# A change to a kernel

A Trainium2 kernel in raw Bass. Each change is traced through the code before it is run; then its result is given, and at the end why.

## The inputs

From the reference program:

~~~python
D_MODEL = 1024
BATCH = 1
SEQ = 512
DEPTH = 1
DEC_BATCH = 8
DEC_SEQ = 8
PAST_LEN = 1024
PAGE_SIZE = 128
POOL_WIDTH = D_MODEL // 2
POOL_WINDOWS = (2, 4, 8, 16)
POOL_GROUPS = len(POOL_WINDOWS)
POOL_GROUP_WIDTH = POOL_WIDTH // POOL_GROUPS
POOL_STATE = max(POOL_WINDOWS) - 1
HEAD_DIM = 64
N_HEADS = (D_MODEL - POOL_WIDTH) // HEAD_DIM
N_KV = 2
REP = N_HEADS // N_KV
NSA_WIDTH = N_HEADS * HEAD_DIM
KV_WIDTH = N_KV * HEAD_DIM
L_CMP = 32
STRIDE = 16
L_SEL = 64
TOP_N = 16
WINDOW = 512
N_BUCKETS = 32
MAX_DIST = 128
D_FF = ((8 * D_MODEL // 3 + 127) // 128) * 128
IN_WIDTH = POOL_WIDTH + NSA_WIDTH + 6 * KV_WIDTH + 3 * N_HEADS
ALPHA = (2.0 * DEPTH) ** 0.25
BETA = (8.0 * DEPTH) ** -0.25
Q_BLOCK = 64
LN_EPS = 1e-5
NEG = -1e30
kernel_name = "hymba_pool_nsa_macaron_decode_step"
~~~

The reference program's inputs, by name, type and shape:

~~~text
x_prompt: float32 [1, 512, 1024]
x_sample: float32 [8, 8, 1024]
c_prompt: float32 [1, 1024]
c_sample: float32 [8, 1024]
cache_k_cmp: float32 [1, 80, 128, 2, 64]
cache_v_cmp: float32 [1, 80, 128, 2, 64]
cache_k_slc: float32 [1, 80, 128, 2, 64]
cache_v_slc: float32 [1, 80, 128, 2, 64]
page_table: int32 [8, 8]
state_k_win: float32 [1, 8, 512, 2, 64]
state_v_win: float32 [1, 8, 512, 2, 64]
state_pool: float32 [1, 8, 15, 512]
w_ada: float32 [1, 1024, 9216]
b_ada: float32 [1, 9216]
ln_gain: float32 [1, 3, 1024]
ln_bias: float32 [1, 3, 1024]
w_ffn1_in: float32 [1, 1024, 5632]
w_ffn1_out: float32 [1, 2816, 1024]
w_ffn2_in: float32 [1, 1024, 5632]
w_ffn2_out: float32 [1, 2816, 1024]
w_in: float32 [1, 1024, 1816]
w_phi_k1: float32 [1, 2048, 64]
w_phi_k2: float32 [1, 64, 64]
w_phi_v1: float32 [1, 2048, 64]
w_phi_v2: float32 [1, 64, 64]
cmp_pos: float32 [1, 32, 64]
w_pool: float32 [1, 4, 128, 128]
pool_scale: float32 [1, 512]
w_out: float32 [1, 1024, 1024]
rel_bias: float32 [8, 32]
~~~

## The kernel

This version passes the check below. Parts that the changes do not touch are left out, as marked.

~~~python
from contextlib import ExitStack
import numpy as np
import concourse.bass as bass
from concourse import mybir
F32 = mybir.dt.float32
F32R = mybir.dt.float32r
I32 = mybir.dt.int32
ALU = mybir.AluOpType
ACT = mybir.ActivationFunctionType
AX = mybir.AxisListType
P = 128
D = 1024
KT = D // P
TP = 512
NB = 8
NI = 8
TS = NB * NI
T = TP + TS
HT = T // 2
NC = 1 + NB
FF = 2816
FT = FF // P
NH, NG, REP, DH = 8, 2, 4, 64
PAST, PAGE = 1024, 128
NPG = PAST // PAGE
WIN = 512
LC, STR = 32, 16
CP = (TP - LC) // STR + 1
CS = (PAST - LC) // STR + 1
# ... lines 30 to 42 left out
WCH = KT * P
OUTK = (8, 7, 7)
# ... lines 45 to 47 left out
CH0, SL0 = {}, {}
_c, _s = 0, [0, 0]
for _n, _k, _a, _b in PHASES:
    CH0[_n], SL0[_n] = _c, tuple(_s)
# ... lines 52 to 55 left out
SHIFT = (0, 24, 48)
SCALE = (8, 32, 56)
GATE = (16, 40, 64)
ACOL = 256
ADA_PRE, ADA_IN, ADA_OUT = 8, FT, 36 - 8 - FT
# ... lines 61 to 66 left out
def build(nc, x_prompt, x_sample, c_prompt, c_sample, cache_k_cmp, cache_v_cmp, cache_k_slc, cache_v_slc,
# ... lines 68 to 72 left out
    ds = bass.ds
    with ExitStack() as ctx:
# ... lines 75 to 78 left out
        XT = sb("XT", [P, KT, T])
        RAW = sb("RAW", [P, 2, WCH])
        WH = sb("WH", [P, 2, WCH], F32R)
        WL = sb("WL", [P, 2, WCH], F32R)
        AW = sb("AW", [P, 2, WCH])
        ADA = sb("ADA", [P, 72, NC])
        PV = sb("PV", [P, PV_N])
        CT = sb("CT", [P, KT, 32])
        SEL = sb("SEL", [P, NC])
# ... lines 88 to 90 left out
        IX = sb("IX", [1, NB * NPG], I32)
        T2 = sb("T2", [P, 2, T])
        RSUM = sb("RSUM", [P, P])
        COV = sb("COV", [P, NBLK])
        JV = sb("JV", [P, NBLK - 3])
# ... lines 96 to 101 stand in the diff
        HH = sb("HH", [P, FT, T], F32R, over)
        HL = sb("HL", [P, FT, T], F32R, over)
        over.close()
        AR2N, AR1N = 2 * KT * T, 2 * FT * T
        AR2 = sb("AR2", [P, AR2N])
        AR1 = sb("AR1", [P, AR1N])
        def carve(ar, size, sizes):
            at, out = 0, {}
            for name, n in sizes:
                out[name] = ar[:, at:at + n]
                at += n
# ... lines 113 to 121 stand in the diff
        BTD = nc.dram_tensor("bt_dram", [NH, BTW], F32, kind="Internal").ap()
        BWD = nc.dram_tensor("bw_dram", [NH, BWW], F32, kind="Internal").ap()
        raw_full = [sem("raw_full0"), sem("raw_full1")]
        hi_done = sem("hi_done")
        split_done = sem("split_done")
        chunk_mm = sem("chunk_mm")
        slot_free = [sem("slot_free0"), sem("slot_free1")]
        ada_full = [sem("ada_full0"), sem("ada_full1")]
        apre_full = [sem(f"apre_full{n}") for n in range(ADA_PRE)]
        ada_mm = sem("ada_mm")
        ada_s = sem("ada_s")
        ada_sum = sem("ada_sum")
# ... lines 134 to 145 left out
        x_t = sem("x_t")
# ... lines 147 to 162 left out
        u_split = sem("u_split")
# ... lines 164 to 173 left out
        def load_chunk(sp, n, slot, parts):
            sp.wait_ge(split_done, n + 1)
            for dst, src in parts:
                sp.dma_start(dst, src).then_inc(raw_full[slot], 16)
# ... lines 178 to 180 left out
        for ph, k, _a2, _b2 in PHASES:
            if k:
                RF0[ph] = tuple(tot)
                for j in range(k):
                    tot[(CH0[ph] + j) % 2] += 16 * DMAS[ph]
        def landed(ph, slot, k):
            return RF0[ph][slot] + 16 * DMAS[ph] * (k + 1)
        def hi(act, n, slot, full):
            act.wait_ge(raw_full[slot], full)
            act.wait_ge(chunk_mm, n + 1)
            nc.scalar.activation(WH[:, slot, :], RAW[:, slot, :], ACT.Copy).then_inc(hi_done, 1)
        def lo(dve, n, slot):
# ... lines 193 to 206 stand in the diff
                                                  R[:, k, h * HT:(h + 1) * HT], start=(k == 0 and q == 0),
# ... lines 208 to 213 stand in the diff
                if made is not None:
                    pe.wait_ge(u_split, made + k + 1)
                for q, (W, R) in enumerate(((WH, RH), (WH, RL), (WL, RH))):
                    for h in range(2):
                        mm = nc.tensor.matmul(ps[:, 2 * uslot + h, 0:HT], W[:, wslot, k * P:(k + 1) * P],
                                              R[:, k0 + k, h * HT:(h + 1) * HT],
                                              start=(first and k == 0 and q == 0),
                                              stop=(last and k == nk - 1 and q == 2))
            mm.then_inc(chunk_mm, 1)
        def next_chunk(ph, j):
# ... lines 224 to 229 left out
        def split_args(ph, j, it=None, per=0):
            n = CH0[ph] + j
            slot = n % 2
            k = (j - (slot - CH0[ph]) % 2) // 2
            full = landed(ph, slot, k)
            if it is not None:
                n = n + it * per
                full = full + it * (16 * DMAS[ph] * (per // 2))
            return n, slot, full
        AFTER = ("ffn1_in", "w_in", "ffn2_in")
        UCNT = (0, 1, 3)
        def mod_dve(m, i):
            buf = T2[:, m % 2, :]
            if m >= 2:
                nc.vector.wait_ge(u_split, KT * UCNT[i] + m - 1)
# ... lines 245 to 248 left out
            sc = ADA[:, SCALE[i] + m, 1:NC].unsqueeze(2).to_broadcast([P, NB, NI])
# ... lines 250 to 252 left out
            nc.vector.tensor_tensor(us, us, sh, ALU.add).then_inc(u32_ready, 1)
        def mod_lo(dve, m, i):
            dve.wait_ge(uh_done, KT * UCNT[i] + m + 1)
            nc.vector.tensor_tensor(UL[:, m, :], T2[:, m % 2, :], UH[:, m, :].bitcast(F32),
                                    ALU.subtract).then_inc(u_split, 1)
        def mod_hi(act, m, i):
            act.wait_ge(u32_ready, KT * i + m + 1)
            nc.scalar.activation(UH[:, m, :], T2[:, m % 2, :], ACT.Copy).then_inc(uh_done, 1)
        SQ = AR2[:, 0:KT * T].rearrange("p (m t) -> p m t", m=KT)
        def ln_pe(pe, i):
            s0, s1 = SL0[f"ln{i}"]
            pe.wait_ge(sum_ready, i + 1)
            pe.wait_ge(slot_free[0], s0 + 1)
# ... lines 266 to 268 left out
            pe.wait_ge(slot_free[1], s1 + 1)
# ... lines 270 to 275 left out
        def add_squares(dve, i, m):
            dve.wait_ge(sq_ready, KT * i + m + 2)
            nc.vector.tensor_tensor(SQ[:, m, :], SQ[:, m, :], SQ[:, m + 1, :], ALU.add).then_inc(sq_added, 1)
        def ln_dve(dve, i, mod):
            dve.wait_ge(stat_mm, i + 1)
            nc.vector.tensor_scalar(tok2(MU[:, :]), psv(0), 1.0 / D, None, ALU.mult).then_inc(slot_free[0], 1)
            nc.vector.drain()
            for m in range(KT):
                nc.vector.tensor_tensor(XT[:, m, :], XT[:, m, :], MU[:, :], ALU.subtract).then_inc(centered, 1)
# ... lines 285 to 292 left out
            r.then_inc(slot_free[1], 1)
            nc.vector.drain()
            for m in range(KT + 1):
                if m < KT:
                    nc.vector.tensor_tensor(XT[:, m, :], XT[:, m, :], RS[:, :], ALU.mult).then_inc(normed, 1)
                if mod is not None and m >= 1:
                    mod_lo(dve, m - 1, mod)
        def ln_act(act, i, mod):
            for m in range(KT):
                act.wait_ge(centered, KT * i + m + 1)
                nc.scalar.activation(SQ[:, m, :], XT[:, m, :], ACT.Square).then_inc(sq_ready, 1)
# ... lines 304 to 309 left out
            for m in range(KT):
# ... lines 311 to 316 left out
                if m >= 2:
                    act.wait_ge(u_split, KT * UCNT[mod] + m - 1)
# ... lines 319 to 323 left out
                nc.scalar.activation(UH[:, m, TP:T], T2[:, m % 2, TP:T], ACT.Copy).then_inc(uh_done, 1)
        def ln_pool(pool, i, mod):
            for m in range(KT):
                pool.wait_ge(normed, KT * i + m + 1)
                if m >= 2:
                    pool.wait_ge(u_split, KT * UCNT[mod] + m - 1)
                xs = XT[:, m, TP:T].rearrange("p (b t) -> p b t", b=NB)
                us = T2[:, m % 2, TP:T].rearrange("p (b t) -> p b t", b=NB)
                sc = ADA[:, SCALE[mod] + m, 1:NC].unsqueeze(2).to_broadcast([P, NB, NI])
# ... lines 333 to 335 left out
                nc.gpsimd.tensor_tensor(us, us, sh, ALU.add).then_inc(us_ready, 1)
                pool.wait_ge(xn_read, KT * i + m + 1)
                nc.gpsimd.tensor_scalar(XT[:, m, :], XT[:, m, :], PV[:, PV_G + 8 * i + m:PV_G + 8 * i + m + 1],
                                        PV[:, PV_B + 8 * i + m:PV_B + 8 * i + m + 1], ALU.mult, ALU.add).then_inc(ln_out, 1)
        def residual(dve, m, s, gate, count):
# ... lines 341 to 347 left out
            nc.vector.tensor_tensor(buf[:, TP:T].rearrange("p (b t) -> p b t", b=NB),
                                    ps[:, 2 * s + 1, TP - HT:HT].rearrange("p (b t) -> p b t", b=NB),
                                    g[:, 0, 1:NC].unsqueeze(2).to_broadcast([P, NB, NI]),
                                    ALU.mult).then_inc(slot_free[s], 1)
            nc.vector.drain()
            nc.vector.scalar_tensor_tensor(out=XT[:, ds(m, 1), :], in0=XT[:, ds(m, 1), :], scalar=ALPHA,
                                           in1=buf.unsqueeze(1), op0=ALU.mult, op1=ALU.add)
            nc.vector.drain()
            nc.vector.tensor_tensor(RS[:, :].unsqueeze(1), RS[:, :].unsqueeze(1), XT[:, ds(m, 1), :], ALU.add)
        def ffn_pe(pe, i):
            a, b = f"ffn{i}_in", f"ffn{i}_out"
            def in_body(it, first):
                for j in range(4):
                    s = j % 2
# ... lines 362 to 369 stand in the diff
                            ada_part(pe, n, j // 2, 0)
                            ada_part(pe, n, j // 2, 1)
                            ada_add(pe, n - 1, 1 - j // 2, 4, it * (4 * NC) + (j // 2) * 2 * NC)
            in_body(0, True)
            with pe.Fori(1, FT // 2) as it:
                in_body(it, False)
            if i == 1:
                ada_add(pe, ADA_PRE + ADA_IN - 1, 1, 4, 2 * ADA_IN * NC)
            pe.wait_ge(hl_done, FT * i + 1)
            def out_body(it, ada):
                for s in range(2):
                    pe.wait_ge(slot_free[s], SL0[b][s] + 1 + it)
                    k0 = 0
# ... lines 383 to 397 left out
        def ffn_act(act, i):
# ... lines 399 to 404 left out
            for j in range(4):
                q = 4 * (FT // 2 - 1) + j
                ph, k = next_chunk(a, q)
# ... lines 408 to 418 left out
        def in_act(act, i, a, it, j, nxt):
# ... lines 420 to 424 left out
            if j % 2 == 0:
                act.wait_ge(chunk_mm, CH0[a] + it * 4 + (j + 3))
                nc.scalar.activation(tok2(MU[:, :]), psv(0), ACT.Silu).then_inc(slot_free[0], 1)
            else:
                act.wait_ge(slot_free[1], SL0[a][1] + 2 + it * 2 + j // 2)
                nc.scalar.activation(HH[:, ds(f, 1), :], T2[:, 0, :].unsqueeze(1), ACT.Copy).then_inc(hh_done, 1)
            if i == 1 and j == 3:
                ada_copy(act, it * 2 + (ADA_PRE + 1), 1, 1)
        def in_dve(dve, i, a, it, j, nxt):
# ... lines 434 to 436 left out
            if j % 2 == 1:
                dve.wait_ge(slot_free[0], SL0[a][0] + 2 + it * 2 + j // 2)
                dve.wait_ge(chunk_mm, CH0[a] + it * 4 + (j + 3))
                dve.wait_ge(hl_done, FT * (i - 1) + 1 + f)
                nc.vector.tensor_tensor(tok2(T2[:, 0, :]), tok2(MU[:, :]), psv(1), ALU.mult).then_inc(slot_free[1], 1)
                dve.wait_ge(hh_done, FT * (i - 1) + 1 + f)
                nc.vector.tensor_tensor(HL[:, ds(f, 1), :], T2[:, 0, :].unsqueeze(1),
                                        HH[:, ds(f, 1), :].bitcast(F32), ALU.subtract).then_inc(hl_done, 1)
        def ffn_dve(dve, i):
# ... lines 446 to 461 left out
            def out_body(it, nxts):
                for s in range(2):
                    for c in range(3):
                        nx = nxts(3 * s + c)
                        if nx:
                            lo(dve, nx[0], nx[1])
                    residual(dve, it * 2 + s, s, 0 if i == 1 else 2, CH0[b] + it * 6 + (3 * s + 2 + 3))
                nc.vector.drain()
            with dve.Fori(0, KT // 2 - 1) as it:
                out_body(it, lambda j: split_args(b, j + 1, it, 6))
            out_body(KT // 2 - 1, lambda j: (lambda q: split_args(*q) if q else None)(
                next_chunk(b, 6 * (KT // 2 - 1) + j)))
            nc.vector.drain()
# ... lines 475 to 490 stand in the diff
            def out_body(it, ada):
                for j in range(6):
                    slot = (CH0[b] + j) % 2
                    c = j % 3
                    k0, nk = sum(OUTK[:c]), OUTK[c]
                    load_chunk(sp, CH0[b] + it * 6 + j, slot,
                               [(RAW[:, slot, 0:nk * P].rearrange("p (k n) -> p k n", k=nk),
                                 w2v[:, k0:k0 + nk, ds((it * 2 + j // 3) * P, P)])])
                    if ada and j % 3 == 1:
                        ada_load(sp, it * 2 + (j // 3 + ADA_PRE + ADA_IN), 0)
# ... lines 501 to 506 left out
        wav = w_ada[0].rearrange("(k p) n -> p k n", p=P)
        def ada_load(sp, n, half):
            sp.wait_ge(ada_mm, n * 2 + (half + 1))
            sp.dma_start(AW[:, half, :].rearrange("p (k n) -> p k n", k=4),
                         wav[:, 4 * half:4 * half + 4, ds(n * ACOL, ACOL)]).then_inc(ada_full[half], 16)
        def ada_part(pe, n, odd, half, pre=None):
            if half == 0:
                pe.wait_ge(ada_s, n + 1)
            if pre is None:
                pe.wait_ge(ada_full[half], (n - ADA_PRE) * 16 + 16)
                src = AW[:, half, :]
            else:
                pe.wait_ge(apre_full[n], 16)
                src = pre[:, half * 4 * ACOL:(half + 1) * 4 * ACOL]
            for k in range(4):
                mm = nc.tensor.matmul(ps[32 * k:32 * k + 32, 6 + odd, 0:ACOL], CT[:, 4 * half + k, :],
# ... lines 523 to 538 stand in the diff
                                    PV[:, dst:dst + n].unsqueeze(2).to_broadcast([P, n, NC]), ALU.add)
            nc.vector.drain()
        def ada_fold(i):
            g = PV[:, PV_G + 8 * (i - 1):PV_G + 8 * i].unsqueeze(2).to_broadcast([P, KT, NC])
            b = PV[:, PV_B + 8 * (i - 1):PV_B + 8 * i].unsqueeze(2).to_broadcast([P, KT, NC])
            sc, sh = (ADA[:, q[i]:q[i] + KT, :] for q in (SCALE, SHIFT))
            tmp = MU[:, 0:KT * NC].rearrange("p (t c) -> p t c", c=NC)
            nc.vector.tensor_tensor(tmp, sc, b, ALU.mult)
            nc.vector.drain()
            nc.vector.tensor_tensor(sh, sh, tmp, ALU.add)
            nc.vector.tensor_tensor(sc, sc, g, ALU.mult)
            nc.vector.drain()
        def ada_evac_in(dve):
            dve.wait_ge(ada_sum, 2 + ADA_PRE + 1 + ADA_IN)
# ... lines 553 to 557 left out
        def ada_evac_out(dve):
            dve.wait_ge(ada_sum, 2 + ADA_PRE + 1 + ADA_IN + ADA_OUT)
# ... lines 560 to 569 left out
        QT = v1["QT"].rearrange("p (m t) -> p m t", m=15)
        NAT = v1["NAT"].rearrange("p (t n) -> p t n", t=5)
        NATP = v1["PX"][:, 0:1024].rearrange("p (t n) -> p t n", t=2)
        MKC, MVC, MKS, MVS, MKW, MVW, MG = 8, 9, 10, 11, 12, 13, 14
# ... lines 574 to 577 left out
        def win_parts(slot, c0, c1):
            wv = w_in[0].rearrange("(k p) n -> p k n", p=P)
            dst = RAW[:, slot, :].rearrange("p (k n) -> p k n", k=KT)
            return [(dst[:, :, 0:64], wv[:, :, c0]), (dst[:, :, 64:128], wv[:, :, c1])]
        NATG = []
# ... lines 583 to 587 left out
        def attn_sp(sp):
            a = "w_in"
            n0 = CH0[a]
            def columns(it, at, j, c0, c1, b):
                load_chunk(sp, it * 2 + (n0 + at + j), (n0 + j) % 2, win_parts((n0 + j) % 2, ds(c0, 64), ds(c1, 64)))
                if b is not None:
                    sp.wait_ge(chunk_mm, 2 + CH0["w_in"])
# ... lines 595 to 597 left out
            for kv, w1 in enumerate((w_phi_k1, w_phi_v1)):
                sp.dma_start(WPHI[:, kv], w1[0].rearrange("(l p) h -> p l h", p=P)).then_inc(phi_full, 16)
# ... lines 600 to 614 left out
            slot = n0 % 2
            dst = RAW[:, slot, :].rearrange("p (k n) -> p k n", k=KT)
# ... lines 617 to 620 left out
            def out_load(q, j):
                slot = (n0 + j) % 2
                cols = ds((q + j) * P, P)
                dst = RAW[:, slot, :].rearrange("p (k n) -> p k n", k=KT)
# ... lines 625 to 631 left out
            sp.dma_start(POSN[0:LP, :], cmp_pos[0].rearrange("(l q) d -> l (q d)", q=2)).then_inc(pos_in, 16)
            sp.dma_start(SPN[0:NB * PST, :], state_pool[0].rearrange("b t n -> (b t) n")).then_inc(spn_in, 16)
            sp.wait_ge(phi_zero, 1)
            for W2, src in ((W2K, w_phi_k2), (W2V, w_phi_v2)):
                for g in range(2):
                    sp.dma_start(W2[64 * g:64 * g + 64, 64 * g:64 * g + 64], src[0]).then_inc(phi2_full, 16)
# ... lines 638 to 641 left out
            for h in (0, 4):
                sp.dma_start(GS[:, h:h + 4, :], bass.AP(BTD.tensor, 1 + h * BTW, [[1, P], [BTW, 4], [1, 512]])).then_inc(gs_in, 16)
            sp.wait_ge(conv_done, 2)
            for b in range(2):
                sp.dma_start(AWF[64 * b:64 * b + 64, 0:PAST + NI],
                             bass.AP(BTD.tensor, EOFF - 7, [[BTW, NH], [1, NI], [1, PAST + NI]])).then_inc(sb_in, 16)
                sp.dma_start(AWF[64 * b:64 * b + 64, 1032:1032 + WIN + NI],
                             bass.AP(BWD.tensor, EOFF - 7, [[BWW, NH], [1, NI], [1, WIN + NI]])).then_inc(sb_in, 16)
            sp.wait_ge(kv_out, 16 * KV_STORES)
            sp.wait_ge(rev_done, 2)
            for c, src in enumerate((s_vs[0], s_vw[0, :, WIN - NI:WIN])):
                sp.dma_start(VNW[0:NI, :, c, :], src.rearrange("b i g d -> i b (g d)")).then_inc(vnw_in, 16)
            sp.wait_ge(gd_out, 48)
            with nc.allow_non_contiguous_dma(reason="a few gates"):
                for b in range(2):
                    for c in range(3):
                        sp.dma_start(GR[64 * b:64 * b + 64, :, c:c + 1],
                                     bass.AP(GD.tensor, c * NB * 64 + b * 64, [[1, 64], [128, 4], [1, 1]])).then_inc(gr_in, 16)
            sp.wait_ge(vc_ready, 1)
            with sp.Fori(0, 4) as it:
                sp.wait_ge(sk_t, it * 6 + 6)
                for b in range(2):
# ... lines 664 to 666 left out
                    sp.dma_start(KWN[:, b], state_k_win[0, ds(it * 2 + b, 1)].rearrange("a (j p) g d -> p (a j) (g d)", p=P)).then_inc(kwn_full, 16)
# ... lines 668 to 670 left out
        def attn_pool(pool):
            pool.wait_ge(ix_in, 16)
            pool.wait_ge(chunk_mm, 2 + CH0["w_in"])
# ... lines 674 to 684 left out
            for c in range(3):
                pool.dma_start(GD[c].rearrange("b h i -> h b i"),
                               QT[NH * c:NH * c + NH, MG, TP:T].rearrange("h (b i) -> h b i", b=NB)).then_inc(gd_out, 16)
# ... lines 688 to 692 left out
            for k, (dp, dsm) in enumerate(((p_kc, s_kc), (p_vc, s_vc), (p_ks, s_ks), (p_vs, s_vs), (p_kw, s_kw), (p_vw, s_vw))):
# ... lines 694 to 699 left out
                pool.dma_start(row.rearrange("b t g d -> b t (g d)"), NAT[0:TS, 4, c:c + P]).then_inc(kv_out, 16)
            for dst, src in ((s_kw, state_k_win), (s_vw, state_v_win)):
                pool.dma_start(dst[0, :, 0:WIN - NI].rearrange("b t g d -> b (t g d)").rearrange("b (x y) -> b x y", y=1024),
                               src[0, :, NI:WIN].rearrange("b t g d -> b (t g d)").rearrange("b (x y) -> b x y", y=1024)).then_inc(kv_out, 16)
# ... lines 704 to 707 left out
            pool.dma_start(s_pool[0, :, PST - NI:PST], NATP[0:TS, 1, :]).then_inc(natp_out, 16)
# ... lines 709 to 717 left out
            for g, w in enumerate(POOLW):
# ... lines 719 to 738 left out
                nc.gpsimd.tensor_tensor(us, ns_[:, :, PST:23], us, ALU.subtract).then_inc(pooled, 1)
            with pool.Fori(0, REP) as it:
                for g in range(NG):
# ... lines 742 to 745 left out
                    nc.gpsimd.tensor_tensor(o, o, TMPO[g][:, 1], ALU.add).then_inc(added[g], 1)
# ... lines 747 to 750 left out
            with pool.Fori(0, 4) as it:
# ... lines 752 to 755 left out
                nc.gpsimd.tensor_copy(KTW[:, :, WIN:WIN + NI],
                                      QT[:, MKW, ds(it * 16 + TP, 16)].rearrange("p (b i) -> p b i", b=2)).then_inc(sq_copy, 1)
                pool.wait_ge(sav_done, it + 1)
                for b in range(2):
                    pool.dma_start(VWN[:, b], state_v_win[0, ds(it * 2 + b, 1)].rearrange("a (j p) g d -> p (a j) (g d)", p=P)).then_inc(vwn_full, 16)
# ... lines 761 to 770 left out
        def nat_pe(pe, k0, k1):
            for k in range(k0, k1):
                t, tiles, dst = NATG[k]
# ... lines 774 to 779 left out
        def nat_act(act, k0, k1):
            for k in range(k0, k1, 2):
                t, tiles, dst = NATG[k]
# ... lines 783 to 785 left out
        def nat_dve(dve, k0, k1):
            for k in range(k0 + 1, k1, 2):
                t, tiles, dst = NATG[k]
# ... lines 789 to 791 left out
        def attn_pe(pe):
# ... lines 793 to 913 left out
            def turn_keys(it):
                pe.wait_ge(ksn_full, it * 256 + 256)
                pe.wait_ge(kwn_full, it * 32 + 32)
                for k in range(6):
                    pe.wait_ge(sk_a, it * 6 + (k + 1))
                    for j in range(4):
                        src = KSN[:, k // 2, 4 * (k % 2) + j, :] if k < 4 else KWN[:, k - 4, j, :]
                        mm = nc.tensor.transpose(ps[:, 4 + k % 2, j * P:(j + 1) * P], src, IDN[:, :])
                    mm.then_inc(sk_t, 1)
            def pair_pe(it, last):
# ... lines 924 to 942 left out
                nc.tensor.matmul(ps[:, 6, 128:128 + NBLK], SPC[0:CS, :], COV[0:CS, :], start=True, stop=True).then_inc(im1, 1)
                pe.wait_ge(im_ready, it + 1)
                nc.tensor.matmul(ps[:, 6, 160:160 + NBLK], RSUM[:, :], IM[:, :], start=True, stop=True).then_inc(im2, 1)
                for k, (eng_sem, cnt, cols) in enumerate(((sp_win, 1, [XW0 + j * P for j in range(4)]),
# ... lines 947 to 991 left out
            with pe.Fori(0, 4) as it:
                for j in range(2):
                    pe.wait_ge(slot_free[j], SL0[a][j] + 1 + it)
                    product(pe, it * 2 + (CH0[a] + j), (CH0[a] + j) % 2, j, 0, KT, UH, UL, True, True,
                            made=2 * KT if j == 0 else None)
        def attn_act(act):
            a = "w_in"
            def evac(m, s, scale, n):
                act.wait_ge(chunk_mm, n + 3)
                dst = QT[:, ds(m, 1), :].rearrange("p a (h t) -> p (a h) t", h=2)
                nc.scalar.activation(dst, psv(s), ACT.Copy, scale=scale).then_inc(slot_free[s], 1)
# ... lines 1003 to 1006 left out
            for m0, its, scale in ((4, 2, QSC), (8, 3, 1.0)):
                with act.Fori(0, its) as it:
                    for j in range(2):
                        n, slot, full = split_args(a, m0 + j + 1, it, 2)
# ... lines 1011 to 1013 left out
            act.wait_ge(chunk_mm, CH0[a] + 14 + 3)
            nc.scalar.activation(tok2(QT[0:24, MG, :]), ps[0:24, 0:2, 0:HT], ACT.Sigmoid).then_inc(slot_free[0], 1)
# ... lines 1016 to 1020 left out
            nc.scalar.activation(GN.rearrange("p c h t -> p (c h) t"),
                                 ps[:, 4, 0:P].rearrange("p (t n) -> p n t", t=4)[:, 0:24, :], ACT.Copy).then_inc(gn_ready, 1)
            act.wait_ge(spn_t, 1)
            nc.scalar.activation(EXS.rearrange("p g b t -> p (g b t)"), ps[:, 6, 0:480], ACT.Copy).then_inc(exs_ready, 1)
# ... lines 1025 to 1029 left out
            nc.scalar.activation(G[:, 0:4, :], GS[:, 0:4, ::-1], ACT.Copy).then_inc(rev_done, 1)
# ... lines 1031 to 1044 left out
            nc.scalar.activation(WBI[:, :], AWF[:, 1032:1032 + WIN + NI][:, ::-1], ACT.Copy).then_inc(rev_done, 1)
# ... lines 1046 to 1048 left out
            nc.scalar.activation(PTC[:, 0:4, :].rearrange("p h n -> p (h n)"), ps[:, 2, :], ACT.Copy).then_inc(cpt_a, 1)
            with act.Fori(0, REP) as it:
                for i in range(16):
# ... lines 1052 to 1056 left out
                    if i % 2 == 1:
                        k = i - 1
                        nk = (item(k)[1] + 1) * P
                        act.wait_ge(t_done, it * 16 + (k + 5))
                        act.wait_ge(av_done, it * 16 + (k + 1))
                        nc.scalar.activation(PT[:, 0, 0:nk], ps[:, 4, 0:nk], ACT.Copy).then_inc(pt_a, 1)
            for r in range(2):
                act.wait_ge(o_t, r + 1)
                nc.scalar.activation(QT[:, 4 + r, 0:TP], ps[:, r, :], ACT.Copy).then_inc(o_a, 1)
# ... lines 1066 to 1070 left out
            def keys(it):
                act.wait_ge(ss_mm, it + 1)
                for k in range(6):
                    act.wait_ge(sk_t, it * 6 + (k + 7))
                    dst = KTS[:, k // 2, 512 * (k % 2):512 * (k % 2) + 512] if k < 4 else KTW[:, k - 4, 0:512]
                    nc.scalar.activation(dst, ps[:, 4 + k % 2, :], ACT.Copy).then_inc(sk_a, 1)
            def pair_act(it, load, last):
# ... lines 1078 to 1082 left out
                nc.scalar.activation(SPC[0:CS, :], ps[0:CS, 6, 0:P], ACT.Copy).then_inc(spc_ev, 1)
# ... lines 1084 to 1087 left out
                nc.scalar.activation(SPT[:, 0:512], ps[:, 4, :], ACT.Copy).then_inc(sp_a, 1)
# ... lines 1089 to 1094 left out
                nc.scalar.activation(SPT[:, 1024:1536], ps[:, 4, :], ACT.Copy).then_inc(sp_a, 1)
# ... lines 1096 to 1113 left out
            for m in range(KT):
                nc.scalar.activation(UH[:, m, :], QT[:, m, :], ACT.Copy).then_inc(uh_done, 1)
            for j in range(8):
                hi(act, *split_args(*next_chunk("w_out", j)))
        def attn_dve(dve):
            a = "w_in"
            for j in range(1, 15):
                n, slot, _f = split_args(*next_chunk(a, j))
# ... lines 1122 to 1152 left out
            nc.vector.tensor_reduce(SUMC[:, :, :], PCX[:, :, :, :], AX.X, ALU.add)
# ... lines 1154 to 1156 left out
                                           op0=ALU.is_lt, op1=ALU.mult).then_inc(cp_ready, 1)
            nc.vector.drain()
            nc.vector.tensor_tensor(WC[:, :, :], WC[:, :, :], GN[:, 0], ALU.mult)
            dve.wait_ge(cpt, 2)
# ... lines 1161 to 1167 stand in the diff
                nc.vector.tensor_tensor(ONAT[:, t, :].rearrange("p (r g n) -> p r g n", r=REP, g=NG),
                                        ps[:, 4 + t, :].rearrange("p (r g n) -> p r g n", r=REP, g=NG),
                                        WC[:, :, t].rearrange("p (g r) -> p r g", g=NG).unsqueeze(3).to_broadcast([P, REP, NG, DH]),
                                        ALU.mult).then_inc(on_init, 1)
            nc.vector.drain()
            with dve.Fori(0, REP) as it:
# ... lines 1174 to 1182 left out
                def evac(i):
                    nk = (item(i)[1] + 1) * P
                    dve.wait_ge(t_done, it * 16 + (i + 5))
                    dve.wait_ge(av_done, it * 16 + (i + 1))
                    nc.vector.tensor_copy(PT[:, 1, 0:nk], ps[:, 5, 0:nk]).then_inc(pt_d, 1)
# ... lines 1188 to 1191 left out
                nc.vector.tensor_copy(QS.unsqueeze(1), QT[:, ds(it + 5, 1), 0:TP]).then_inc(qs_ready, 1)
                evac(15)
                for g in range(NG):
                    dve.wait_ge(av_done, it * 16 + (17 + g))
                nc.vector.reciprocal(MU[:, 32:48], MU[:, 16:32])
                nc.vector.drain()
                for g in range(NG):
# ... lines 1199 to 1204 stand in the diff
                                            WGT[:, g].unsqueeze(3).to_broadcast([P, 2, 4, DH]), ALU.mult).then_inc(comb[g], 1)
            for r in range(2, 4):
                dve.wait_ge(o_t, r + 1)
                nc.vector.tensor_copy(QT[:, 4 + r, 0:TP], ps[:, r, :]).then_inc(o_d, 1)
# ... lines 1209 to 1212 left out
            nc.vector.memset(SX[:, XC0 + CS:XC0 + P], 0.0)
            dve.wait_ge(gr_in, 96)
            nc.vector.drain()
            with dve.Fori(0, 4) as it:
# ... lines 1217 to 1219 left out
                nc.vector.tensor_reduce(NMC, SX[:, XC0:XC0 + CS], AX.X, ALU.min).then_inc(scx, 1)
# ... lines 1221 to 1271 left out
                nc.vector.tensor_tensor(OW[:, 0:DH], OW[:, 0:DH], SO[:, 2], ALU.add).then_inc(ow_ready, 1)
                nc.vector.drain()
            for m in range(KT):
                dve.wait_ge(uh_done, KT * 2 + m + 1)
                nc.vector.tensor_tensor(UL[:, m, :], QT[:, m, :], UH[:, m, :].bitcast(F32), ALU.subtract).then_inc(u_split, 1)
            nc.vector.memset(RS[:, :], 0.0)
            nc.vector.drain()
            dve.wait_ge(ln_out, KT)
            for j in range(8):
                n, slot, _f = split_args(*next_chunk("w_out", j))
                lo(dve, n, slot)
                residual(dve, j, j % 2, 1, CH0["w_out"] + j + 3)
            nc.vector.drain()
# ... lines 1285 to 1291 stand in the diff
        oPM = 15 * T + NB * PAST - 4 * LP * 32
        PM = AR1[:, oPM:oPM + 4 * LP * 32].rearrange("p (v g l n) -> p v g l n", v=2, g=NG, l=LP)
        v3 = carve(AR2, AR2N, [("SBI", PAST + NI), ("WBI", WIN + NI), ("KSN", 2 * PAST), ("KWN", 2 * WIN), ("VWN", 2 * WIN),
                               ("KTS", 2 * (PAST + NI)), ("KTW", 2 * (WIN + NI))])
        SBI, WBI = v3["SBI"], v3["WBI"]
        KSN = v3["KSN"].rearrange("p (b j n) -> p b j n", b=2, j=NPG)
        KWN = v3["KWN"].rearrange("p (b j n) -> p b j n", b=2, j=4)
        VWN = v3["VWN"].rearrange("p (b j n) -> p b j n", b=2, j=4)
        KTS = v3["KTS"].rearrange("p (b t) -> p b t", b=2)
        KTW = v3["KTW"].rearrange("p (b t) -> p b t", b=2)
# ... lines 1302 to 1353 left out
        pooled = sem("pooled")
# ... lines 1355 to 1423 left out
                mm.then_inc(kt_t, 1)
        def conv_pe(pe, kv):
            pe.wait_ge(kt_a, 8 * kv + 10)
            pe.wait_ge(kt_d, 8 * kv + 10)
# ... lines 1428 to 1434 stand in the diff
                for q in range(2):
                    src = QT[64 * g:64 * g + 64, MKC + kv, :]
                    src = bass.AP(src.tensor, src.offset + q, [list(src.ap[0]), [2, LP], [STR, CP]])
                    dst = PM[64 * q:64 * q + 64, kv, g, :, 0:CP]
                    if kv:
                        nc.scalar.activation(dst, src, ACT.Copy)
                    else:
                        nc.vector.tensor_copy(dst, src)
            for g in range(NG):
                if kv:
                    nc.scalar.activation(PM[:, kv, g, :, CP], ps[:, 5, 0:LP], ACT.Copy).then_inc(pm_ready, 1)
                else:
                    nc.vector.tensor_copy(PM[:, kv, g, :, CP], ps[:, 5, 0:LP]).then_inc(pm_ready, 1)
        def compress_evac(eng, kv, q):
            for b in range(NB):
                eng.wait_ge(kt_t, 8 * kv + b + 1)
# ... lines 1451 to 1457 stand in the diff
                        ev = nc.vector.tensor_copy(dst, src)
                ev.then_inc((kt_a, kt_d)[q], 1)
        def key_page(eng, it, b, j):
            page = eng.value_load(IX[0:1, ds(it * 16 + (b * NPG + j), 1)], min_val=0, max_val=79)
            eng.dma_start(KSN[:, b, j, :], cache_k_slc[0, ds(page, 1)].rearrange("a p g d -> (a p) (g d)")).then_inc(ksn_full, 16)
# ... lines 1463 to 1478 left out
        def _(sp):
            sp.dma_start(CN[0:1, :], c_prompt).then_inc(c_in, 16)
            sp.dma_start(CN[1:NC, :], c_sample).then_inc(c_in, 16)
            for at, src in ((PV_BADA, b_ada[0].rearrange("(t p) -> t p", p=P)),
                            (PV_G, ln_gain[0].rearrange("s (t p) -> (s t) p", p=P)),
                            (PV_B, ln_bias[0].rearrange("s (t p) -> (s t) p", p=P)),
                            (PV_PS, pool_scale[0].rearrange("(t p) -> t p", p=P))):
                sp.dma_start(PVN[at:at + src.shape[0], :], src).then_inc(vec_in, 16)
            for t in range(4):
                sp.dma_start(XN[:, t, :], x_prompt[0, t * P:(t + 1) * P, :]).then_inc(x_in, 16)
# ... lines 1489 to 1497 stand in the diff
            for t in range(5):
                sp.wait_ge(y_a, t + 1)
                sp.wait_ge(y_d, t + 1)
                dst = y_p[0, t * P:(t + 1) * P, :] if t < 4 else y_s.rearrange("b t n -> (b t) n")
                sp.dma_start(dst, YN[0:P if t < 4 else TS, t, :]).then_inc(y_out, 16)
# ... lines 1503 to 1558 left out
        def _(act):
            act.sem_inc(kt_a, 2)
            act.sem_inc(ada_s, 2)
            act.sem_inc(sk_a, 2)
            act.sem_inc(so_a, 1)
            act.wait_ge(c_in, 32)
            nc.scalar.activation(CSL[0:NC, :], CN[0:NC, :], ACT.Silu).then_inc(c_silu, 1)
            act.wait_ge(c_t, 1)
# ... lines 1567 to 1583 stand in the diff
            ln_act(act, 0, 1)
            attn_act(act)
            ln_act(act, 1, 2)
            ffn_act(act, 2)
            ln_act(act, 2, None)
            for t in range(5):
                n = P if t < 4 else TS
                act.wait_ge(y_t, t + 1)
                nc.scalar.activation(YN[0:n, t, 0:512], ps[0:n, 2 * t % 8, :], ACT.Copy).then_inc(y_a, 1)
        @block.tensor
        def _(pe):
            pe.sem_inc(chunk_mm, 2)
            pe.sem_inc(ada_mm, 2)
            pe.sem_inc(ada_sum, 2)
# ... lines 1598 to 1611 left out
            for f in range(KT):
                s = f % 2
                pe.wait_ge(slot_free[s], f // 2 + 1)
                for t in range(4):
                    nc.tensor.transpose(ps[:, 2 * s, t * P:(t + 1) * P], XN[:, t, f * P:(f + 1) * P], IDN[:, :])
                nc.tensor.transpose(ps[:, 2 * s + 1, 0:TS], XN[0:TS, 4, f * P:(f + 1) * P],
# ... lines 1618 to 1629 stand in the diff
            ln_pe(pe, 1)
            ffn_pe(pe, 2)
            ln_pe(pe, 2)
            for s in range(2):
                pe.wait_ge(slot_free[s], SL0["y"][s] + 1)
            def y_tile(t, m):
                n = P if t < 4 else TS
                return nc.tensor.transpose(ps[0:n, 2 * t % 8 + m // 4, (m % 4) * P:(m % 4 + 1) * P],
                                           XT[:, m, t * P:t * P + n], IDN[:, :])
# ... lines 1639 to 1651 left out
        def _(dve):
# ... lines 1653 to 1657 left out
            dve.sem_inc(comb[1], 1)
            dve.sem_inc(sx_slc, 1)
            dve.sem_inc(so_comb, 1)
            dve.sem_inc(slot_free[0], 1)
            dve.sem_inc(slot_free[1], 1)
# ... lines 1663 to 1681 stand in the diff
            ln_dve(dve, 1, 2)
            ffn_dve(dve, 2)
            ln_dve(dve, 2, None)
            for t in range(5):
                n = P if t < 4 else TS
                dve.wait_ge(y_t, t + 1)
                nc.vector.tensor_copy(YN[0:n, t, 512:D], ps[0:n, 2 * t % 8 + 1, :]).then_inc(y_d, 1)
_INS = ['x_prompt', 'x_sample', 'c_prompt', 'c_sample', 'cache_k_cmp', 'cache_v_cmp', 'cache_k_slc', 'cache_v_slc',
        'page_table', 'state_k_win', 'state_v_win', 'state_pool', 'w_ada', 'b_ada', 'ln_gain', 'ln_bias',
        'w_ffn1_in', 'w_ffn1_out', 'w_ffn2_in', 'w_ffn2_out', 'w_in', 'w_phi_k1', 'w_phi_k2', 'w_phi_v1', 'w_phi_v2',
# ... lines 1692 to 1712 left out
~~~

## The check

Each version is built for the chip and then run in the instruction-level simulator with its race detector on. The run must end, and the outputs must be finite and agree with the reference within bounds. A version can fail by a data race, a semaphore race, a deadlock, NaN or inf, wrong values, a read of memory that it has not written, or a refusal by the build. The simulator fills memory that was never written with NaN and refuses most reads of bytes that still belong to an earlier tile. The race detector takes semaphore waits and drains, with what follows from them, as order. Queue order serves between TensorE's matmuls and transposes, except in the row-tile case below; on another engine it does not order a compute instruction's write after an earlier compute instruction's read, whatever the distance. It also counts as data races, when nothing orders them, two engines on one PSUM bank and 32-partition quadrant, reads included; two matmuls from different row tiles of one tiling mode into one bank and quadrant; and two Pool instructions in which different Q7 cores both read or both write the same 16 partitions, the cores being counted from each operand's start partition. A wait on an engine's compute instruction covers its earlier compute instructions. Most reads of SBUF or PSUM bytes last written under another tensor's name are refused, padding included.

## Change 1, to the kernel above

~~~diff
--- before.py
+++ after.py
@@ -96,6 +96,7 @@
         RCN = sb("RCN", [P, PST])
         MU = sb("MU", [P, T])
         RS = sb("RS", [P, T])
+        ADS = RS[:, 0:2 * ACOL]
         over = ExitStack()
         UH = sb("UH", [P, KT, T], F32R, over)
         UL = sb("UL", [P, KT, T], F32R, over)
@@ -113,9 +114,10 @@
             assert at <= size, (at, size)
             return out
         v0 = carve(AR1, AR1N, [("XN", 5 * D), ("CN", D), ("CSL", D), ("PVN", P), ("TAB", NBKT), ("BT", BTW), ("BW", BWW),
-                               ("AP", ADA_PRE * 1024)])
-        AP1, AP2 = (v.rearrange("p (s n) -> p s n", n=KT * ACOL) for v in (v0["AP"], AR2[:, 0:ADA_PRE * 1024]))
-        APRE = [(AP1, AP2)[n % 2][:, n // 2, :] for n in range(ADA_PRE)]
+                               ("AP", (ADA_PRE - 1) * KT * ACOL)])
+        AP = v0["AP"].rearrange("p (s n) -> p s n", n=KT * ACOL)
+        APRE = [AP[:, n, :] for n in range(ADA_PRE - 1)] + [AW[:, :, :].rearrange("p s n -> p (s n)")]
+        PRE = [c for q in range(ADA_PRE // 2) for c in (q, q + ADA_PRE // 2)]
         XN = v0["XN"].rearrange("p (t n) -> p t n", t=5)
         CN, CSL, PVN, TAB, BT, BW = (v0[k] for k in ("CN", "CSL", "PVN", "TAB", "BT", "BW"))
         ps = ctx.enter_context(nc.psum_tensor("ps", [P, 8, 512], F32))
@@ -193,14 +195,16 @@
             dve.wait_ge(hi_done, n + 1)
             nc.vector.tensor_tensor(WL[:, slot, :], RAW[:, slot, :], WH[:, slot, :].bitcast(F32),
                                     ALU.subtract).then_inc(split_done, 1)
-        def first_pair(pe, ph, made):
+        def first_begin(pe, ph):
             pe.wait_ge(split_done, CH0[ph] + 1 + 3)
             for s in range(2):
                 pe.wait_ge(slot_free[s], SL0[ph][s] + 1)
-            for k in range(KT):
-                pe.wait_ge(u_split, made + k + 1)
-                for s in range(2):
-                    w = (CH0[ph] + s) % 2
+        def first_step(pe, ph, made, k0, nk):
+            for s in range(2):
+                w = (CH0[ph] + s) % 2
+                for k in range(k0, k0 + nk):
+                    if s == 0:
+                        pe.wait_ge(u_split, made + k + 1)
                     for q, (W, R) in enumerate(((WH, UH), (WH, UL), (WL, UH))):
                         for h in range(2):
                             mm = nc.tensor.matmul(ps[:, 2 * s + h, 0:HT], W[:, w, k * P:(k + 1) * P],
@@ -208,6 +212,11 @@
                                                   stop=(k == KT - 1 and q == 2))
                     if k == KT - 1:
                         mm.then_inc(chunk_mm, 1)
+        def first_pair(pe, ph, made):
+            first_begin(pe, ph)
+            for k in range(KT - 2):
+                first_step(pe, ph, made, k, 1)
+            first_step(pe, ph, made, KT - 2, 2)
         def product(pe, n, wslot, uslot, k0, nk, RH, RL, first, last, made=None):
             pe.wait_ge(split_done, n + 3)
             for k in range(nk):
@@ -362,8 +371,8 @@
                     if not first or j > 1:
                         pe.wait_ge(slot_free[s], SL0[a][s] + 1 + it * 2 + j // 2)
                         product(pe, CH0[a] + it * 4 + j, (CH0[a] + j) % 2, s, 0, KT, UH, UL, True, True)
-                    elif j == 0:
-                        first_pair(pe, a, KT * (0 if i == 1 else 3))
+                    elif j == 0 and i == 2:
+                        first_pair(pe, a, KT * 3)
                     if i == 1:
                         n = it * 2 + (j // 2 + ADA_PRE)
                         if j % 2 == 1:
@@ -475,16 +484,26 @@
             dve.sem_inc(sum_ready, 1)
             if i == 1:
                 ada_evac_out(dve)
+        def ffn_in_load(sp, i, it, j, w1):
+            a = f"ffn{i}_in"
+            slot = (CH0[a] + j) % 2
+            col = (it * 2 + j // 2) * P + (j % 2) * FF
+            load_chunk(sp, CH0[a] + it * 4 + j, slot,
+                       [(RAW[:, slot, :].rearrange("p (k n) -> p k n", k=KT),
+                         w1[0].rearrange("(k p) n -> p k n", p=P)[:, :, ds(col, P)])])
         def ffn_sp(sp, i, w1, w2):
             a, b = f"ffn{i}_in", f"ffn{i}_out"
-            w1v = w1[0].rearrange("(k p) n -> p k n", p=P)
             w2v = w2[0].rearrange("(k p) n -> p k n", p=P)
-            with sp.Fori(0, FT // 2) as it:
+            if i == 1:
                 for j in range(4):
-                    slot = (CH0[a] + j) % 2
-                    col = (it * 2 + j // 2) * P + (j % 2) * FF
-                    load_chunk(sp, CH0[a] + it * 4 + j, slot,
-                               [(RAW[:, slot, :].rearrange("p (k n) -> p k n", k=KT), w1v[:, :, ds(col, P)])])
+                    if j >= 2:
+                        ffn_in_load(sp, 1, 0, j, w1)
+                    if j % 2 == 1:
+                        ada_load(sp, j // 2 + ADA_PRE, 0)
+                        ada_load(sp, j // 2 + ADA_PRE, 1)
+            with sp.Fori(1 if i == 1 else 0, FT // 2) as it:
+                for j in range(4):
+                    ffn_in_load(sp, i, it, j, w1)
                     if i == 1 and j % 2 == 1:
                         ada_load(sp, it * 2 + (j // 2 + ADA_PRE), 0)
                         ada_load(sp, it * 2 + (j // 2 + ADA_PRE), 1)
@@ -523,16 +542,16 @@
                                       src[:, k * ACOL:(k + 1) * ACOL], start=(half == 0), stop=(half == 1),
                                       tile_position=(0, 32 * k))
             mm.then_inc(ada_mm, 1)
-        def ada_add(pe, n, odd, bank, col):
+        def ada_add(pe, n, odd, bank, col, src=T2[:, 1, 0:2 * ACOL]):
             pe.wait_ge(ada_s, n + 3)
             for c in range(2):
-                mm = nc.tensor.matmul(ps[:, bank, ds(col + c * NC, NC)], T2[:, 1, odd * ACOL + c * P:odd * ACOL + (c + 1) * P],
+                mm = nc.tensor.matmul(ps[:, bank, ds(col + c * NC, NC)], src[:, odd * ACOL + c * P:odd * ACOL + (c + 1) * P],
                                       SEL[:, :], start=True, stop=True)
             mm.then_inc(ada_sum, 1)
-        def ada_copy(act, n, odd, late):
+        def ada_copy(act, n, odd, late, dst=T2[:, 1, 0:2 * ACOL]):
             act.wait_ge(ada_mm, n * 2 + 4)
             act.wait_ge(ada_sum, n + 1 + late)
-            nc.scalar.activation(T2[:, 1, odd * ACOL:(odd + 1) * ACOL], ps[:, 6 + odd, 0:ACOL], ACT.Copy).then_inc(ada_s, 1)
+            nc.scalar.activation(dst[:, odd * ACOL:(odd + 1) * ACOL], ps[:, 6 + odd, 0:ACOL], ACT.Copy).then_inc(ada_s, 1)
         def ada_evac(dst, bank, c0, n):
             nc.vector.tensor_tensor(ADA[:, dst:dst + n, :],
                                     ps[:, bank, c0:c0 + n * NC].rearrange("p (t c) -> p t c", c=NC),
@@ -1161,7 +1180,6 @@
             nc.vector.tensor_copy(PTC[:, 4:8, :].rearrange("p h n -> p (h n)"), ps[:, 3, :]).then_inc(cpt_d, 1)
             nc.vector.drain()
             nc.vector.tensor_copy(QS, QT[:, 4, 0:TP]).then_inc(qs_ready, 1)
-            dve.wait_ge(pooled, 4)
             for t in range(4):
                 if t == 0:
                     dve.wait_ge(ocm, 1)
@@ -1199,6 +1217,7 @@
                     nc.vector.tensor_tensor(WGT[:, g], WGT[:, g], GN[:, 1:3, ds(it + 4 * g, 1), :].rearrange("p c a t -> p c (a t)"),
                                             ALU.mult)
                 nc.vector.drain()
+                dve.wait_ge(pooled, 4)
                 for g in range(NG):
                     dve.wait_ge(added[g], it + 1)
                     nc.vector.tensor_tensor(TMPO[g], ps[:, 6 + g, :].rearrange("p (c t n) -> p c t n", c=2, t=4),
@@ -1285,7 +1304,7 @@
             dve.sem_inc(sum_ready, 1)
         v2 = carve(AR2, AR2N, [("KT8", NB * PAST), ("W2K", P), ("W2V", P), ("POSN", P), ("HG", 536)])
         LP = LC // 2
-        KT8 = v2["KT8"].rearrange("p (g b t) -> p g b t", g=NG, b=NB)
+        KT8 = v2["KT8"].rearrange("p (g b l j) -> p g b l j", g=NG, b=NB, l=8)
         W2K, W2V, POSN, HG = (v2[k] for k in ("W2K", "W2V", "POSN", "HG"))
         WPHI = AW[:, :, :].rearrange("p v (l n) -> p v l n", l=LP)
         PG = AR1[:, 15 * T:15 * T + 2 * NB * PAST].rearrange("p (s j n) -> p s j n", s=2 * NB, j=NPG // 2)
@@ -1428,7 +1447,7 @@
             for l in range(LP):
                 for g in range(NG):
                     mm = nc.tensor.matmul(ps[64 * g:64 * g + 64, 4 + kv, 0:NB * CS], WPHI[:, kv, l, :],
-                                          KT8[:, g, :, l:l + 8 * (CS - 1) + 1:8], start=(l == 0), stop=(l == LP - 1))
+                                          KT8[:, g, :, l % 8, l // 8:l // 8 + CS], start=(l == 0), stop=(l == LP - 1))
             mm.then_inc(conv_done, 1)
         def prompt_blocks(eng, kv):
             for g in range(NG):
@@ -1451,7 +1470,8 @@
                 if kv:
                     eng.wait_ge(conv_done, 1)
                 for g in range(NG):
-                    dst, src = KT8[64 * q:64 * q + 64, g, b, :], ps[64 * g:64 * g + 64, 2 * (b % 2) + q, :]
+                    dst = KT8[64 * q:64 * q + 64, g, b]
+                    src = ps[64 * g:64 * g + 64, 2 * (b % 2) + q, :].rearrange("p (j l) -> p l j", l=8)
                     if q == 0:
                         ev = nc.scalar.activation(dst, src, ACT.Copy)
                     else:
@@ -1489,9 +1509,12 @@
             sp.dma_start(XN[0:TS, 4, :], x_sample.rearrange("b t n -> (b t) n")).then_inc(x_in, 16)
             sp.dma_start(TAB[0:NH, :], rel_bias).then_inc(tab_in, 16)
             sp.dma_start(IX[:, :], page_table.rearrange("(a b) n -> a (b n)", a=1)).then_inc(ix_in, 16)
-            for n in range(ADA_PRE):
+            for n, c in enumerate(PRE):
                 sp.dma_start(APRE[n].rearrange("p (k n) -> p k n", k=KT),
-                             wav[:, :, n * ACOL:(n + 1) * ACOL]).then_inc(apre_full[n], 16)
+                             wav[:, :, c * ACOL:(c + 1) * ACOL]).then_inc(apre_full[n], 16)
+                if n == 1:
+                    for j in range(2):
+                        ffn_in_load(sp, 1, 0, j, w_ffn1_in)
             ffn_sp(sp, 1, w_ffn1_in, w_ffn1_out)
             attn_sp(sp)
             ffn_sp(sp, 2, w_ffn2_in, w_ffn2_out)
@@ -1567,17 +1590,20 @@
             act.wait_ge(consts, 1)
             nc.scalar.activation(CT[:, :, 0:NC], ps[:, 6, 0:KT * NC].rearrange("p (k c) -> p k c", c=NC),
                                  ACT.Copy).then_inc(ct_ready, 1)
-            for f in range(KT):
-                s = f % 2
+            for f in range(0, KT, 2):
                 act.wait_ge(x_t, f + 1)
-                nc.scalar.activation(XT[:, f, 0:TP], ps[:, 2 * s, :], ACT.Copy)
-                nc.scalar.activation(XT[:, f, TP:T], ps[:, 2 * s + 1, 0:TS], ACT.Copy).then_inc(slot_free[s], 1)
-            with act.Fori(0, ADA_PRE // 2) as it:
+                nc.scalar.activation(XT[:, f, 0:TP], ps[:, 0, :], ACT.Copy)
+                nc.scalar.activation(XT[:, f, TP:T], ps[:, 1, 0:TS], ACT.Copy).then_inc(slot_free[0], 1)
+            for q in range(ADA_PRE // 2):
                 for n in range(2):
-                    ada_copy(act, it * 2 + n, n, 0)
-            for j in range(2):
-                hi(act, *split_args("ffn1_in", j))
-            for m in range(KT):
+                    ada_copy(act, 2 * q + n, n, 0, ADS)
+                if q == 0:
+                    for j in range(2):
+                        hi(act, *split_args("ffn1_in", j))
+                else:
+                    for m in (2 * q - 2, 2 * q - 1):
+                        mod_hi(act, m, 0)
+            for m in (KT - 2, KT - 1):
                 mod_hi(act, m, 0)
             act.wait_ge(bt_out, 32)
             ffn_act(act, 1)
@@ -1618,12 +1644,19 @@
                                     IDN[0:TS, 0:TS]).then_inc(x_t, 1)
             pe.wait_ge(ct_ready, 1)
             pe.wait_ge(consts, 2)
-            for n in range(ADA_PRE):
-                for j in range(2):
-                    ada_part(pe, n, n % 2, j, APRE[n])
-                if n:
-                    ada_add(pe, n - 1, (n - 1) % 2, 5, (n - 1) * 2 * NC)
-            ada_add(pe, ADA_PRE - 1, 1, 5, (ADA_PRE - 1) * 2 * NC)
+            def ada_pair(q):
+                for n in (2 * q, 2 * q + 1):
+                    for j in range(2):
+                        ada_part(pe, n, n % 2, j, APRE[n])
+                for n in (2 * q, 2 * q + 1):
+                    ada_add(pe, n, n % 2, 5 - q % 2, n * 2 * NC, ADS)
+            ada_pair(0)
+            ada_pair(1)
+            first_begin(pe, "ffn1_in")
+            for q in range(ADA_PRE // 2):
+                first_step(pe, "ffn1_in", 0, 2 * q, 2)
+                if q + 2 < ADA_PRE // 2:
+                    ada_pair(q + 2)
             ffn_pe(pe, 1)
             ln_pe(pe, 0)
             attn_pe(pe)
@@ -1663,19 +1696,27 @@
             dve.wait_ge(pv_t, 1)
             nc.vector.tensor_copy(PV[:, :], ps[:, 4, 0:PV_N])
             nc.vector.drain()
-            dve.wait_ge(ada_sum, 2 + ADA_PRE)
-            ada_evac(0, 5, 0, 2 * ADA_PRE)
-            nc.vector.tensor_scalar(ADA[:, 8:16, :], ADA[:, 8:16, :], 1.0, None, ALU.add)
-            nc.vector.drain()
+            for f in range(1, KT, 2):
+                dve.wait_ge(x_t, f + 1)
+                nc.vector.tensor_copy(XT[:, f, 0:TP], ps[:, 2, :])
+                nc.vector.tensor_copy(XT[:, f, TP:T], ps[:, 3, 0:TS]).then_inc(slot_free[1], 1)
             dve.wait_ge(slot_free[0], 5)
-            dve.wait_ge(slot_free[1], 5)
-            for j in range(2):
-                lo(dve, *split_args("ffn1_in", j)[:2])
-            for m in range(KT + 1):
-                if m < KT:
+            nc.vector.drain()
+            for q in range(ADA_PRE // 2):
+                dve.wait_ge(ada_sum, 2 + 2 * q + 2)
+                c = 4 * q * NC
+                ada_evac(SHIFT[0] + 2 * q, 5 - q % 2, c, 2)
+                ada_evac(SCALE[0] + 2 * q, 5 - q % 2, c + 2 * NC, 2)
+                sc = ADA[:, SCALE[0] + 2 * q:SCALE[0] + 2 * q + 2, :]
+                nc.vector.tensor_scalar(sc, sc, 1.0, None, ALU.add)
+                nc.vector.drain()
+                if q == 0:
+                    for j in range(2):
+                        lo(dve, *split_args("ffn1_in", j)[:2])
+                for m in (2 * q, 2 * q + 1):
                     mod_dve(m, 0)
-                if m >= 1:
-                    mod_lo(dve, m - 1, 0)
+                for m in (2 * q, 2 * q + 1):
+                    mod_lo(dve, m, 0)
             ffn_dve(dve, 1)
             ln_dve(dve, 0, 1)
             attn_dve(dve)
~~~

### Trace

1. The hunks in order.
- `ADS = RS[:, 0:2 * ACOL]`, 512 of the 576 columns of RS.
- The preload areas: seven slots in AR1, the eighth is AW, nothing in AR2; `PRE` permutes the chunks.
- `first_pair` is split into `first_begin` and `first_step`.
- `ffn_pe` skips the first pair for i == 1.
- `ffn_sp` peels trip 0; chunks 0 and 1 are loaded in the prologue.
- `ada_add` and `ada_copy` take a buffer.
- The wait `pooled >= 4` moves into the REP loop.
- KT8 becomes (g b l j), with its evacuation and conv reads.
- ACT and DVE share the XT copies; the ada work, u splitting and first products are interleaved by pairs.

2. Preload space and aliases. AR1N = 2·22·576 = 25344. The carve is 5120+1024+1024+128+NBKT+BTW+BWW+14336; BTW and BWW stand in left-out lines, so the total cannot be formed, and `assert at <= size` guards it. AR2 shares bytes with UH and UL, AR1 with HH and HL. Can UH be written over chunks still being read? No chunk lies in AR2 now. The first HH write follows `slot_free[1]`, which follows `chunk_mm`, which follows every ada_pair on PE, so AP is dead by then.

3. AW as slot 7. `ada_load(sp, 8, 0)` waits `ada_mm >= 17`. The semaphore starts at 2 and each part adds 1, so 17 means 15 parts: n = 7 half 0 is done. Half 1 waits 18, all 16 parts. Half 0 reads columns 0:1024 and WCH = 1024, so the halves match.

4. Chunk mapping. PRE = [0,4,1,5,2,6,3,7]. Positions 2q and 2q+1 hold chunks q and q+4: tiles 2q, 2q+1 (shift) and 8+2q, 9+2q (scale). They land at columns 4q·NC and 4q·NC+2·NC. `ada_evac(SHIFT[0] + 2 * q, ..., c, 2)` and the SCALE line at `c + 2 * NC` read just those; the largest end is 8·18 = 144 of 512.

5. Banks 4 and 5. ada_pair uses `5 - q % 2`: 5, 4, 5, 4. Is bank 4 free of the PV read when pair 1 writes it? PE at f = 3 waited `slot_free[1] >= 2`, given by DVE's f = 1 copy, which follows the PV copy. Pair 2 rewrites bank 5 after first_step(q=0) waited `u_split >= 2`, which DVE gives after its q = 0 evacuation; pair 3 follows `u_split >= 4` likewise. The dummy `ada_add(pe, 7, ...)` on bank 4 in trip 0 of `in_body` comes after `u_split >= 8`, so DVE's q = 3 read is finished.

6. Semaphores of the ada chain. Copy n waits `ada_mm >= 2n+4` (both parts) and `ada_sum >= n+1`: copy 2 needs 3, so add 0 has read ADS half 0; copy 7 needs 8, so adds 0 to 5. Part 2 waits `ada_s >= 3`, copy 0 out of bank 6. Add n waits n+3, its own copy. DVE waits 4, 6, 8, 10. All meet their producers.

7. Does the new interleaving lock? PE runs pairs 0 and 1 with ACT alone. ACT copies 0 and 1, then does hi on chunks 0 and 1 (`chunk_mm` starts at 2; RAW was loaded after preload n = 1, needing `split_done` 1 and 2). DVE at q = 0 needs ada_sum 4 and hi_done 2, then mod_dve 0, 1; mod_lo needs ACT's q = 1 mod_hi, after copies 2, 3 from pair 1. first_begin needs split_done 4 = 2+2 and slot_free 5 = 1+4. Pair 2 needs u_split 2; copies 4, 5 then let ACT reach mod_hi 2, 3; pair 3 needs u_split 4; the last mod_hi 6, 7 follow the loop. No cycle. SP blocks on ada_load(8) until pair 3, and chunks 2 and 3 are not needed before that. Trip 0 then needs ada_load(9) at 19 and 20, met by parts of n = 8; Fori starts at it = 1 with n = 10.

8. T2. mod_dve m waits `u_split >= m - 1`, so mod_lo m-2 has read the buffer, and mod_lo in turn waited for mod_hi. The dummy add reads T2[:, 1, 256:512], written by mod_dve 7 and ordered by u_split 8. ACT's next copy (n = 8) writes 0:256 after ada_mm 20, hence after u_split 8; n = 9 waits ada_sum 11, after the dummy. The dummy value is finite, and its extra count is the `+ 1` in ada_evac_in.

9. ADS and RS. Could DVE zero RS under PE's read? DVE passed ada_sum 10 before ffn_dve. RS serves as a normaliser before ffn2, so the left-out ffn_dve lines have to clear it each time. Whether the left-out Pool setup borrows RS is not printed.

10. XT copies. ACT handles even f from banks 0, 1, DVE odd f from 2, 3. slot_free reaches 5 on each. DVE waits `slot_free[0] >= 5` and drains for its own writes, so both halves of XT precede mod_dve.

11. first_step. Per pair, s = 0 waits u_split for k and k+1, and s = 1 reuses them. start only at k = 0, q = 0; banks 0 to 3 are separate from 4 to 7, and the Trainium skill says that first_mm clears bits only in its own bank, so interleaved ada matmuls leave the sums alone. chunk_mm rises for s = 0 and then s = 1, after each slot's last product. ffn2 uses k = 0..5 singly, then 6, 7.

12. KT8. Old index t = 8j + l. The conv read was l + 8c; it is now [l % 8][l // 8 + c], the same index; l = 15, c = 62 gives j = 63 of 64. The source `(j l) -> p l j` and the destination are both [64, 8, 64]. A strided PSUM read is legal for ACT and DVE.

13. Pooled. Its wait used to precede the ONAT initialisation and now precedes the TMPO write. Does ONAT, or anything written in the loop before that line, share bytes with Pool's pooling scratch? The carve deciding this is left out. The placement directly before TMPO fits TMPO being the sharer, and Pool's adds still follow on_init. This stays open, with no printed line against it.

14. Forecast: the printed chains of banks, semaphores and indices all close. The riskiest new access is pair 2 and 3 rewriting banks 5 and 4 under DVE's evacuation, closed by `pe.wait_ge(u_split, made + k + 1)`. The remaining doubts are a race through the moved `pooled` wait or an unseen RS use. A pass is expected.

Verdict before the run: it passes the check (chance of passing: 77 in 100).

### Result

The version passed the check. It also gave the right result on a Trainium2 chip.

## Why change 1 passed

A near version failed with a data race:

~~~text
PsumBankConflict: PSUM bank conflict (core 0): PE WRITE(ps) and the earlier DVE READ(ps) both use PSUM bank 5, partitions 0-31, and nothing orders them: the earlier instruction is DVE instruction #11 and engine PE is only synchronized with DVE instructions through #7.
Prior Instruction I-7709 : DVE TensorTensor out=[dt.float32@ADA_set+72:[[648, 128], [1, 18]]] in=[dt.float32@ps_set+2578:[[4096, 128], [1, 18]], dt.float32@PV_set+8:[[124, 128], [1, 2], [0, 9]]] op=AluOpType.add 
[cut]
~~~

From that version to this one:

~~~diff
--- before.py
+++ after.py
@@ -1650,5 +1650,5 @@
                         ada_part(pe, n, n % 2, j, APRE[n])
                 for n in (2 * q, 2 * q + 1):
-                    ada_add(pe, n, n % 2, 5, n * 2 * NC, ADS)
+                    ada_add(pe, n, n % 2, 5 - q % 2, n * 2 * NC, ADS)
             ada_pair(0)
             ada_pair(1)
@@ -1706,6 +1706,6 @@
                 dve.wait_ge(ada_sum, 2 + 2 * q + 2)
                 c = 4 * q * NC
-                ada_evac(SHIFT[0] + 2 * q, 5, c, 2)
-                ada_evac(SCALE[0] + 2 * q, 5, c + 2 * NC, 2)
+                ada_evac(SHIFT[0] + 2 * q, 5 - q % 2, c, 2)
+                ada_evac(SCALE[0] + 2 * q, 5 - q % 2, c + 2 * NC, 2)
                 sc = ADA[:, SCALE[0] + 2 * q:SCALE[0] + 2 * q + 2, :]
                 nc.vector.tensor_scalar(sc, sc, 1.0, None, ALU.add)
~~~

The weakest place is PSUM between `ada_add` on PE and `ada_evac` on DVE. PE issues `ada_pair(0)` and `ada_pair(1)` with no wait on DVE's evacuation between them. With `5 - q % 2` pair 0 goes to bank 5 and pair 1 to bank 4, so pair 1 cannot meet DVE's reads of pair 0.

Bank 4 held the PV transpose. DVE copies it before its f = 1 XT copy, and PE has already waited `slot_free[1]` >= 2, which that copy gives. Pair 2 returns to bank 5 only after `pe.wait_ge(u_split, made + k + 1)` has reached 2; the `mod_lo` that gives it follows the q = 0 evacuation. Pair 3 returns to bank 4 after `u_split` 4 in the same way.

The near version kept bank 5 for every pair. Its message names a DVE read at `ps_set+2578`, which is 5·512 + 18, going to `ADA_set+72`, which is 8·9: the SCALE evacuation at q = 0. The PE instruction is not printed; it is likely an `ada_add` of pair 1. Columns differ, yet the check's rule, and the PSUM skill page, count bank and 32-partition quadrant, not address.

The trace in hindsight. The forecast was right. Step 5 decided it: it runs the banks as 5, 4, 5, 4, clears bank 4 of the PV read and orders the rewrites by `u_split` 2 and 4. Step 9 (other users of RS) and step 13 (the moved `pooled` wait) rested on left-out lines, as did the unformed AR1 total in step 2; the passing run closes all three for the build and the simulator. The chip run gave the right result, but a right output alone does not prove those orders.

To carry over. When an evacuation that used to follow a PE producer as a whole is split and run among that producer's writes, check each later write against the pending reads by PSUM bank and quadrant, not by column, and find the wait that precedes each return to a bank.
